# A change to a kernel

A Trainium2 kernel in raw Bass. Each change is traced through the code before it is run; then its result is given, and at the end why.

## The inputs

From the reference program:

~~~python
D_MODEL = 1024
BATCH = 1
SEQ = 1024
DEPTH = 1
D_MIX = D_MODEL
D_A = D_MIX // 2
D_B = D_MIX - D_A
CHUNK = 128
H_A = 4
HD_A = D_A // H_A
H_B = 4
HD_B = D_B // H_B
CONV_W = 31
D_FF = 4 * D_MODEL
IN_COLS = 2 * D_A + 2 * D_B
EPS = 1e-6
DEPTH_2 = 2
N_A_LAYERS = DEPTH_2 // 2
N_B_LAYERS = DEPTH_2 - N_A_LAYERS
QB = 128
DA_HEAD_DIM = 64
DA_HEADS = D_MODEL // (2 * DA_HEAD_DIM)
DA_QK = DA_HEADS * 2 * DA_HEAD_DIM
DA_V = DA_HEADS * 2 * DA_HEAD_DIM
DA_IN = 2 * DA_QK + DA_V + DA_V
LAMBDA_INIT = tuple(0.8 - 0.6 * math.exp(-0.3 * l) for l in range(N_A_LAYERS))
SB_HEAD_DIM = 64
SB_HEADS = D_MODEL // SB_HEAD_DIM
SB_W = SB_HEADS * SB_HEAD_DIM
SB_IN = SB_W + SB_W
ROPE_THETA = 500000.0
ROT_DIM = DA_HEAD_DIM // 4
RMS_EPS = 1e-6
_drawn_inputs = setup_inputs
def setup_inputs(seed=0):
    out = dict(first_inputs(seed))
    for name, value in second_inputs(seed + 1).items():
        if name != "x":
            out[name + "_2"] = value
    return out
def setup_inputs(seed=0):
    import zlib
    import numpy as np
    out = dict(_drawn_inputs(seed))
    spreads = {}
    factors = {'sgu_ln_g': 3.856,
     'sgu_ln_b': 8.0,
     'conv_ln_b': 4.939,
     'a_norm_2': 4.021,
     'a_q_norm_2': 8.0,
     'a_k_norm_2': 8.0,
     'a_lq1_2': 7.542,
     'a_lk1_2': 5.4,
     'a_lk2_2': 4.772,
     'a_subln_2': 6.245,
     'kv_norm_2': 7.005,
     'b_norm_2': 7.102}
    for name, (base, spread) in spreads.items():
        noise = np.random.default_rng([zlib.crc32(name.encode()), seed]).standard_normal(out[name].shape)
        drawn = base * np.exp(spread * noise) if base else spread * noise
        out[name] = __import__('jax').numpy.asarray(drawn.astype(out[name].dtype))
    for name, factor in factors.items():
        out[name] = (out[name] * factor).astype(out[name].dtype)
    return out
~~~

## The kernel

This version passes the check below. Parts that the changes do not touch are left out, as marked.

~~~python
import math
from contextlib import ExitStack
import concourse.bass as bass
from concourse import mybir
F32 = mybir.dt.float32
F16 = mybir.dt.float16
BF16 = mybir.dt.bfloat16
I32 = mybir.dt.int32
ALU = mybir.AluOpType
ACT = mybir.ActivationFunctionType
AX = mybir.AxisListType
P = 128
S = 1024
# ... lines 14 to 22 left out
ROWS = {"norm1": 0, "norm2": 8, "final_g": 16, "a_norm_2": 24, "kv_norm_2": 32, "b_norm_2": 40,
# ... lines 24 to 27 left out
NORM = {"norm1": 0, "norm2": 1, "a_norm_2": 3, "kv_norm_2": 4, "b_norm_2": 5}
# ... lines 29 to 31 left out
    def up(self, *key, by=1):
        self.n += by
        self.value[key] = self.n
        return self.sem, by
    def at(self, *key):
        return self.sem, self.value.get(key, 1)
# ... lines 38 to 40 left out
    def then_inc(self, sem, by):
        return self
# ... lines 43 to 45 left out
    def wait_ge(self, sem, value):
        if sem and self.passed.get(sem.name, 0) < value:
            self.passed[sem.name] = value
            if self.engine:
                self.engine.wait_ge(sem, value)
# ... lines 51 to 64 left out
    def tensor_tensor(self, *a):
        return self.engine.tensor_tensor(*a) if self.engine else Nothing()
# ... lines 67 to 89 left out
        self.turn, self.place, self.held, self.before, self.emptied = 0, {}, {}, {}, {}
# ... lines 91 to 104 left out
        up = signal.up(*mark)
# ... lines 106 to 120 left out
MEASURE, CONVERT = {}, {}
for _i in range(7, 38):
    if _i not in (28, 29):
        MEASURE[_i, 1], CONVERT[_i, 2] = _i + 2, _i + 2
for _i in (*range(7, 28), 30, 31, 32, 33, 35):
    del MEASURE[_i, 1], CONVERT[_i, 2]
for _j, _m, _c in ((7, None, (6, 7)), (8, (7, 2), (7, 3)), (9, (7, 7), (8, 1)),
# ... lines 128 to 135 left out
    if _m:
        MEASURE[_m] = _j
LOW = {(_i, _at + 1): _j for (_i, _at), _j in CONVERT.items() if (_i, _at) != (35, 8) and (_i, _at) != (30, 8)}
LOW[36, 1], LOW[31, 1] = 37, 32
SEVEN = range(9, 21, 2)
SECOND, SECOND_LOW = {(_i - 1, 7): _i for _i in SEVEN}, {(_i - 1, 8): _i for _i in SEVEN}
BOUNDED = (24, 25, 26, 27, 30)
def block_kernel(nc, A):
    ctx = ExitStack()
    with ctx:
# ... lines 146 to 148 left out
        def sig(name):
            if name not in signals:
                signals[name] = Signal(ctx.enter_context(nc.semaphore("s_" + name)))
            return signals[name]
        R0 = sb("R0", [P, 8192])
        R1 = sb("R1", [P, 8192])
        R2 = sb("R2", [P, 8192])
        R3 = sb("R3", [P, 4096 + 4 * (S + PAD)])
        RG = sb("RG", [P, 16384])
# ... lines 158 to 209 left out
        SUM = RG[:, 4096:5120].rearrange("p (k n) -> p k n", k=4)
# ... lines 211 to 215 left out
        def quarter(a, low, right):
            return a.rearrange("p (k n) -> p k n", k=8)[:, 4 * low:4 * low + 4, 256 * right:256 * right + 256]
        def seven_w(p, s):
            tile = seven_tile(s)
            return {1: quarter(tile, 0, 0), 2: quarter(tile, 1, 0), 3: seven_extra(s, 2), 4: quarter(tile, 1, 1),
                    5: seven_extra(s, 0), 6: seven_extra(s, 1), 7: quarter(tile, 0, 1)}[p]
# ... lines 222 to 229 left out
        def w_raw(i):
            return RG[:, 12288:16384] if i == 1 else RG[:, 0:4096]
# ... lines 232 to 249 left out
        def flat(name):
            a = A[{"norm1": "norm1_g", "norm2": "norm2_g"}.get(name, name)]
# ... lines 252 to 274 left out
        SQC = R0[:, 0:4096].rearrange("p (m n) -> p m n", m=4)
        tap_diagonals = R0[:, 4096:6144].rearrange("p (w q) -> p w q", w=16)
        gated_abs = R0[:, 6144:8192].bitcast(F16).rearrange("p (j n) -> p j n", j=8)
        gated_sums = mx[:, 16:24]
        MH = [a.bitcast(F16).rearrange("p (s k n) -> p s k n", s=2, k=4) for a in (R3[:, 0:4096], R2[:, 0:4096])]
        SQ3 = R3[:, 4096:8192].rearrange("p (k n) -> p k n", k=8)
        DGM = [OV[:, 512 * n:512 * n + 512].rearrange("p (t q) -> p t q", t=4) for n in range(2)]
        SQ2 = R2[:, 0:4096].rearrange("p (k n) -> p k n", k=8)
        SQ2n = R2[:, 4096:8192].rearrange("p (k n) -> p k n", k=8)
        FT = R2[:, 0:4096].rearrange("p (k n) -> p k n", k=4)
        FH = [R3[:, 4096 * i:4096 * i + 4096].bitcast(F16).rearrange("p (s k n) -> p s k n", s=2, k=4)
# ... lines 286 to 292 stand in the diff
        def seven_h(p, k, s):
            if p in (1, 2, 3):
                return h_rhs(k + (0, 4, 4)[p - 1], p // 3, s)
            if p == 6:
                return h_rhs(k, 1, s)
            return {4: T4H, 5: T1H, 7: T3H}[p][:, s, k, :]
        def sum_half(j, s):
            if j == 2:
                return HT[:, 4:8, 0, s, :, :].rearrange("p t k q -> p k t q")
            return {1: T1H, 3: T3H, 4: T4H}[j][:, s, :, :].rearrange("p k (t q) -> p k t q", t=4)
        def sum_raw(j):
            return {1: T1, 2: T2, 3: T3, 4: T4}[j].rearrange("p k (t q) -> p k t q", t=4)
        def squares_at(name, n, k, j=0):
            if name == "final":
                return SQF[n][:, j if k == 0 else 2 + 3 * j + (k - 1) % 3, :]
            if name == "norm2" and n == 0:
                return SQ3[:, k, :]
            return (SQ2, SQ2n)[n][:, k, :]
# ... lines 311 to 389 left out
        def tensor(e):
            full = sig("bank_full")
# ... lines 392 to 418 left out
            def bound(i):
                b = banks.take(("bound", i))
                e.wait_ge(*sig("w_peak").at(i))
                e.wait_ge(*banks.free(("bound", i)))
                e.matmul(b[:, 0:1], ones[:, :], w_col(i, 0), start=True, stop=True).then_inc(*full.up("bound", i))
            def feed(i, use):
                if CONVERT.get((i, use)) in BOUNDED:
                    bound(CONVERT[i, use])
            def h_ready(name, n):
                if name == "norm1":
                    return lambda k: sig("bank_dve").at("ht", n, k)
                return lambda k: sig("h_low").at(name, n, k)
# ... lines 431 to 630 left out
            for z, (n, c, mi) in enumerate(out_order):
                if z == 10:
                    sums("norm2", 0)
                if z == 11:
                    spread("norm2", 0)
                out_part(1, n, c, mi, range(3, 4) if z < 6 else range(4))
            def up(c):
                for z, (mi, n) in enumerate(half_first):
                    if c == 0 and z == 2:
                        spread("norm2", 1)
                    product_t(UP[c], mi, n, h_rhs, ("up", c, mi, n), ready=h_ready("norm2", n),
                              between=(lambda: sums("norm2", 1)) if (c, z) == (0, 1) else None)
            def up_seven(c):
                i = UP[c]
                for p in (1, 2, 6, 5, 7, 4, 3):
                    for m in range(2):
# ... lines 647 to 657 left out
                        if p in (5, 6, 7, 4):
                            e.wait_ge(*sig("t_low").at({5: 1, 6: 2, 7: 3, 4: 4}[p]))
# ... lines 660 to 867 left out
            for u in range(1, N + 2):
                if u == 1:
                    scores([3])
                elif 2 < u < N - 1:
                    if sb_groups[u + 1][0] < 4:
                        scores([u + 1])
                    elif u % 2:
# ... lines 875 to 931 left out
        def vector(e):
            full, step = sig("bank_full"), sig("dve_step")
            def measure(i):
                e.wait_ge(*sig("raw1" if i == 1 else "raw").at(i))
                e.tensor_reduce(w_col(i, 0), w_raw(i), AX.X, ALU.max,
                                apply_absolute_value=True).then_inc(*sig("w_peak").up(i))
# ... lines 938 to 942 left out
                e.tensor_scalar(inv.bitcast(I32), inv.bitcast(I32), EXPONENT, None,
                                ALU.bitwise_and).then_inc(*step.up())
                e.wait_ge(*step.last())
                return e.reciprocal(f, inv)
            def low_half(high, low, src, f):
                return e.scalar_tensor_tensor(low, src, f, high, ALU.mult, ALU.subtract)
            def seven_low(i, j):
                e.wait_ge(*sig("w_high").at(i, j))
                up = sig("weight").up(i) if j == 2 else sig("seven_low").up(i, j)
                if j == "tile":
                    low_half(seven_tile(0), seven_tile(1), w_raw(i), w_col(i, 2)).then_inc(*up)
# ... lines 954 to 959 stand in the diff
                    e.wait_ge(*full.at(*key))
                    power(w_inv(i), w_col(i, 2), banks.ap(key)[:, 0:1], key=key).then_inc(*sig("w_factor").up(i))
                    return
                e.wait_ge(*sig("w_top").at(i))
                power(w_inv(i), w_col(i, 2), w_col(i, 1), 12 if i in SEVEN else 14).then_inc(*sig("w_factor").up(i))
            def convert(i):
                factor(i)
                convert_low(i)
            def first_peak(j):
                e.wait_ge(*(sig("raw").at(0, 1) if j else sig("raw0").at(0, 0)))
                up = sig("w_peak").up(0) if j else step.up()
                e.tensor_reduce(w_col(0, j), w_raw(0)[:, 2048 * j:2048 * j + 2048], AX.X, ALU.max,
                                apply_absolute_value=True).then_inc(*up)
                if j == 0:
                    e.wait_ge(*step.last())
                    e.tensor_scalar(w_col(0, 0), w_col(0, 0), TINY, None, ALU.max).then_inc(*sig("w_peak").up(0, 0))
# ... lines 976 to 982 left out
                e.reciprocal(w_col(0, 2), w_inv(0)).then_inc(*sig("w_factor").up(0))
            def first_low(q):
                e.wait_ge(*sig("w_high").at(0, q))
                s, a = w_slot(0), 1024 * q
                low_half(s[:, a:a + 1024], s[:, 4096 + a:5120 + a], w_raw(0)[:, a:a + 1024], w_col(0, 2)).then_inc(
                    *(sig("weight").up(0) if q == 3 else sig("weight").up(0, q)))
            def convert_low(i):
                e.wait_ge(*sig("w_high").at(i))
                s = w_slot(i)
                low_half(s[:, 0:4096], s[:, 4096:8192], w_raw(i), w_col(i, 2)).then_inc(*sig("weight").up(i))
# ... lines 993 to 1005 stand in the diff
            def scale(i, inv, j=0):
                e.wait_ge(*sig("weight").at(i))
                e.tensor_tensor(w_scale(i, j), w_inv(i), inv, ALU.mult).then_inc(*sig("w_scale").up(i, j))
            def h_scale(i, norm):
                at = NORM[norm]
                scale(i, HINV[:, at:at + 1])
            def inverse(name, n):
                e.wait_ge(*sig("root").at(name, n))
                e.reciprocal(rs[:, 4 * n:4 * n + 4], st[:, 4 * n:4 * n + 4]).then_inc(*step.up())
            def diagonal(before, key, r):
# ... lines 1016 to 1021 left out
            def normalize(name, n, X, raw, ks=range(8)):
                e.wait_ge(*full.at("spread", name, n))
                b = banks.ap(("spread", name, n))
                for k in ks:
                    if name == "b_norm_2" and (k >= 4 or n):
                        e.wait_ge(*(sig("h_low").at(name, n, k - 4) if k >= 4 else sig("h_low").at(name, 0, k + 4)))
                    up = banks.empty([("spread", name, n)], sig("h_raw"), name, n, k) if k == 7 else sig("h_raw").up(name, n, k)
                    e.scalar_tensor_tensor(raw(k), X[:, k, cols512(n)], gain(name, k), b, ALU.mult, ALU.mult).then_inc(*up)
                    if k:
                        normalize_low(name, n, raw, k - 1)
                if k == 7:
                    normalize_low(name, n, raw, 7)
            def normalize_low(name, n, raw, k):
                e.wait_ge(*sig("h_high").at(name, n, k))
                e.tensor_tensor(HT[:, 4 * n:4 * n + 4, k // 4, 1, k % 4, :], tokens4(raw(k)), HT[:, 4 * n:4 * n + 4, k // 4, 0, k % 4, :],
                                ALU.subtract).then_inc(*sig("h_low").up(name, n, k))
            def residual(X, k, n, key, i, j=0):
# ... lines 1039 to 1041 left out
                e.scalar_tensor_tensor(x, banks.ap(key), w_scale(i, j), x, ALU.mult,
                                       ALU.add).then_inc(*banks.empty([key], sig("bank_dve"), *key))
            def bank_low(key, dst):
                e.wait_ge(*sig("bank_high").at(*key))
                e.scalar_tensor_tensor(dst, banks.ap(key), 2.0 ** -20, bank_high(key), ALU.mult,
                                       ALU.subtract).then_inc(*banks.empty([key], sig("bank_dve"), *key))
# ... lines 1048 to 1075 left out
            def tokens_low(n, k):
                key = ("ht", n, k)
                e.wait_ge(*sig("ht_high").at(n, k))
                e.scalar_tensor_tensor(HT[:, 4 * n:4 * n + 4, k // 4, 1, k % 4, :], tokens4(banks.ap(key)), gain("norm1", k),
                                       HT[:, 4 * n:4 * n + 4, k // 4, 0, k % 4, :], ALU.mult, ALU.subtract).then_inc(
# ... lines 1081 to 1111 left out
            def run_taps(k):
                for m, w in taps_order[taken[0]:taken[0] + k]:
                    first = turned_taps if m == 3 else 0
                    if w == first + 1:
                        e.wait_ge(*sig("glu").at(m, 1))
                        e.tensor_scalar(MIX[:, 4 + m, :], G[:, m, first:first + S], tap(first, m), gain("conv_b", m),
                                        ALU.mult, ALU.add).then_inc(*sig("conv_dve").up(m, first))
                    e.wait_ge(*sig("conv_dve").at(m, w - 1))
                    e.scalar_tensor_tensor(MIX[:, 4 + m, :], G[:, m, w:w + S], tap(w, m), MIX[:, 4 + m, :], ALU.mult,
                                           ALU.add).then_inc(*sig("conv_dve").up(m, w))
# ... lines 1122 to 1133 left out
            for j in range(3):
# ... lines 1135 to 1138 left out
                else:
                    e.scalar_tensor_tensor(bias_parts, bias_part, ident[0:3, j:j + 1], bias_parts, ALU.mult,
                                           ALU.add).then_inc(*step.up())
                if j < 2:
                    e.tensor_tensor(bias, bias, bias_part, ALU.subtract).then_inc(*step.up())
# ... lines 1144 to 1150 left out
            e.tensor_tensor(col(28), col(28), col(27), ALU.add).then_inc(*step.up())
# ... lines 1152 to 1183 left out
            e.tensor_tensor_reduce(LB0[:, 128:192], LB0[:, 128:192], LB0[:, 192:256], 1.0, 0.0, ALU.mult, ALU.add,
                                   lamt[:, 0:1])
            e.tensor_tensor_reduce(LB0[:, 256:320], LB0[:, 256:320], LB0[:, 320:384], 1.0, 0.0, ALU.mult, ALU.add,
                                   lamt[:, 1:2]).then_inc(*sig("lambda_sums").up())
            def attention_gains():
                e.wait_ge(*sig("lambda_exp").at())
                e.tensor_scalar(lamt[:, 4:5], lamt[:, 3:4], -LAM0, None, ALU.add).then_inc(*step.up())
                e.wait_ge(*step.last())
                e.tensor_tensor(lamt[:, 5:6], lamt[:, 4:5], lamt[:, 2:3], ALU.subtract).then_inc(*step.up())
# ... lines 1193 to 1217 left out
            for t in range(NT):
                e.wait_ge(*sig("v_stats").at(t))
                e.scalar_tensor_tensor(V[:, t, :], V[:, t, :], bna[:, t, 0:1], lng, ALU.subtract,
# ... lines 1221 to 1224 left out
            for t in range(NT):
                e.wait_ge(*sig("v_gain").at(t))
                e.wait_ge(*step.last())
                e.scalar_tensor_tensor(V[:, t, :], V[:, t, :], rs[:, 16 + t:17 + t], lnb, ALU.mult,
                                       ALU.add).then_inc(*sig("v_norm").up(t))
# ... lines 1230 to 1287 left out
            def out_residual(part, n, c, mi):
# ... lines 1289 to 1291 left out
                e.scalar_tensor_tensor(x, banks.ap(key), col(31 + c) if part else w_scale(4 + c), x, ALU.mult,
                                       ALU.add).then_inc(*banks.empty([key], sig("bank_dve"), *key))
# ... lines 1294 to 1325 left out
            for z, (n, c, mi) in enumerate(out_order):
                if mi == 0 and n == 0:
                    out_scale(1, c)
                if z == 10:
                    inverse("norm2", 0)
                    diagonal(None, ("norm2", 0), 0)
# ... lines 1332 to 1334 left out
                if 11 <= z < 15:
                    normalize("norm2", 0, XT, lambda k: SQ3[:, k, :], range(2 * z - 22, 2 * z - 20))
            def ff_square(c, z):
                mi, n = half_first[z]
                v = FT[:, mi, cols512(n)]
                e.wait_ge(*sig("bank_act").at("up", c, mi, n))
                e.tensor_tensor_reduce(v, v, v, 1.0, 0.0, ALU.mult, ALU.max,
                                       col(96 + 8 * (c % 2) + z)).then_inc(*sig("ff_square").up(c, z))
            def up(c):
                for z in range(8):
                    if c == 0 and z == 1:
                        inverse("norm2", 1)
                        diagonal(("norm2", 0), ("norm2", 1), 4)
# ... lines 1348 to 1355 stand in the diff
                        ff_square(c, y)
                e.wait_ge(*sig("ff_square").last())
                e.tensor_reduce(col(112 + c % 2), col(96 + 8 * (c % 2), 8), AX.X,
                                ALU.max).then_inc(*sig("ff_peak").up(c))
            def up_sum(c, p, m):
                mi, n = {2: (m, 0), 5: (2 + m, 1), 4: (2 + m, 0), 3: (m, 1)}[p]
                held = FT[:, mi, cols512(n)] if p != 5 else FT[:, mi, cols512(0)]
                key = ("up", c, 5, m) if p == 3 else ("up", c, p, m)
                e.wait_ge(*full.at("up", c, p, m))
                e.wait_ge(*sig("up_copy").at(c, {2: 1, 5: 7, 4: 7, 3: 6}[p], m))
                up = sig("up_sum").up(c, p, m) if p == 5 else banks.empty([key], sig("up_sum"), c, p, m)
                e.tensor_tensor(FT[:, mi, cols512(n)], banks.ap(key), held, ALU.add).then_inc(*up)
# ... lines 1368 to 1374 left out
            def up_seven(c):
                for g in range(14):
                    feed(UP[c], g + 1)
                    if g == 0:
                        h_scale(UP[c], "norm2")
# ... lines 1380 to 1382 left out
                        up_square(c, 2, g - 4)
                    if g in (8, 9):
                        up_sum(c, 5, g - 8)
                    if g in (10, 11):
                        up_sum(c, 4, g - 10)
                        up_square(c, 5, g - 10)
                    if g in (12, 13):
                        up_sum(c, 3, g - 12)
                        up_square(c, 4, g - 12)
                up_square(c, 3, 0)
                up_square(c, 3, 1)
# ... lines 1394 to 1399 stand in the diff
            def split_f(c):
                e.wait_ge(*sig("ff_top").at(c))
                power(col(59 + c % 2), col(114 + c % 2), col(121 + c % 2)).then_inc(*sig("ff_factor").up(c))
                for n in range(2):
                    e.wait_ge(*sig("f_high").at(c, n))
                    low_half(FH[c % 2][:, 0, :, cols512(n)], FH[c % 2][:, 1, :, cols512(n)], FT[:, :, cols512(n)],
                             col(114 + c % 2)).then_inc(*sig("f_low").up(c, n))
            def down(key, use):
                _, c, mi, n = key
                feed(DOWN[c], use)
                if use == 1:
# ... lines 1411 to 1428 left out
                e.wait_ge(*full.at("spread", "final_g", n))
                b = banks.ap(("spread", "final_g", n))
                for k in ks:
                    x = XT[:, k, cols512(n)]
                    up_ = banks.empty([("spread", "final_g", n)], sig("final_x"), n, k) if k == 7 else sig("final_x").up(n, k)
                    e.scalar_tensor_tensor(tokens4(x), tokens4(x), gain("final_g", k), tokens4(b), ALU.mult,
                                           ALU.mult).then_inc(*up_)
            up(0)
            split_f(0)
            up(1)
            e.wait_ge(*full.at("spread", "norm2", 1))
# ... lines 1440 to 1447 stand in the diff
                up_seven(c)
            for j, key in enumerate(ff_end[0]):
                if j == 3:
                    split_f(7)
                down(key, j + 1)
            for j, key in enumerate(ff_end[1]):
                down(key, j + 1)
            for j, key in enumerate(ff_end[2]):
                if j == 6:
                    final_factors(0)
                    diagonal(("norm2", 1), ("a_norm_2", 0), 8)
# ... lines 1459 to 1462 left out
            def qk_norm(u):
# ... lines 1464 to 1471 left out
                e.tensor_reduce(oss[:, 0:8], g3(sqb), AX.X, ALU.add).then_inc(*sig("qk_sum").up(u))
# ... lines 1473 to 1484 left out
            def qk_low(u):
                key = ("qt", u)
                e.wait_ge(*sig("qk_high").at(u))
                e.tensor_tensor(qk_dst(u, 1), banks.ap(key).rearrange("p (h q) -> p h q", h=4), qk_dst(u, 0),
                                ALU.subtract).then_inc(*banks.empty([key], sig("bank_dve"), *key))
# ... lines 1490 to 1519 left out
            for t in range(NT):
                if t == 0:
                    h_scale(28, "a_norm_2")
                    h_scale(29, "a_norm_2")
                    measure(30)
# ... lines 1525 to 1541 left out
            def finish_mean(bt4):
# ... lines 1543 to 1547 left out
                e.scalar_tensor_tensor(m, l1, EPS * P, m, ALU.mult, ALU.add).then_inc(*sig("o_mean").up(bt4))
# ... lines 1549 to 1579 left out
            for u in range(N + 4):
                if u < da_first:
                    top(u, (0, 1))
                elif u < N:
                    top(u, (0,))
                    top(u, (1,))
                if 1 <= u < N + 1:
# ... lines 1587 to 1597 left out
                    for x in range(n):
                        ax = a[:, w * x:w * x + w]
                        join = e.scalar_tensor_tensor(ax, a2[:, w * x:w * x + w], ro[:, x:x + 1], ax, ALU.mult, ALU.add)
                    join.then_inc(*sig("joined_a").up(v))
                if 3 <= u < N + 3 and da_groups[u - 3][1][-1] % 4 == 3:
# ... lines 1603 to 1611 left out
                    e.tensor_reduce(oss2[:, c0:c0 + 4], sqb.rearrange("p (h e) -> p h e", h=4), AX.X,
                                    ALU.add).then_inc(*sig("o_sum").up(i, g))
                if da_first <= u < da_first + 8:
                    j = u - da_first
                    e.wait_ge(*sig("raw").at(31))
                    e.tensor_reduce(col(112 + j), w_raw(31)[:, 512 * j:512 * j + 512], AX.X, ALU.max,
                                    apply_absolute_value=True).then_inc(*step.up())
                if u == da_first + 8:
                    e.wait_ge(*step.last())
                    e.tensor_reduce(w_col(31, 0), col(112, 8), AX.X, ALU.max).then_inc(*sig("w_peak").up(31))
# ... lines 1622 to 1663 left out
            for c in range(2):
                for z, (mi, n) in enumerate(half_first if c == 0 else tile_first):
# ... lines 1666 to 1668 left out
                    if c == 0 and z in (2, 3):
                        normalize("kv_norm_2", 1, X3, lambda k: SQ2n[:, k, :], range(4 * z - 8, 4 * z - 4))
# ... lines 1671 to 1699 left out
            measure(40)
# ... lines 1701 to 1724 left out
            for u in range(N + 3):
# ... lines 1726 to 1751 left out
                if u - 1 in sb_pieces:
                    s = w_slot(40)
                    e.wait_ge(*sig("w_high").at(40, u - 1))
                    low_half(piece(s, u - 1), piece(s[:, 4096:8192], u - 1), piece(w_raw(40), u - 1), w_col(40, 2)).then_inc(
# ... lines 1756 to 1759 left out
            for c in range(2):
                for t in range(NT):
# ... lines 1762 to 1770 left out
                    if (t, c) == (NT - 1, 1):
                        for x in range(2):
# ... lines 1773 to 1775 left out
                            e.scalar_tensor_tensor(h, banks.ap(key)[:, 0:256], cc, h, ALU.mult,
                                                   ALU.add).then_inc(*banks.empty([key], sig("bank_dve"), *key))
                    else:
                        e.wait_ge(*full.at("fo", t, c))
                        e.scalar_tensor_tensor(o, banks.ap(("fo", t, c)), cc, o, ALU.mult, ALU.add).then_inc(
                            *banks.empty([("fo", t, c)], sig("bank_dve"), "fo", t, c))
                    if (c, t) == (0, 1):
                        measure(41)
                    if (c, t) == (0, 3):
                        convert(41)
        def scalar(e):
            full = sig("bank_full")
            def convert(i):
# ... lines 1789 to 1798 left out
                e.activation(w_slot(i)[:, 0:4096], w_raw(i), ACT.Copy, scale=w_col(i, 2)).then_inc(*sig("w_high").up(i))
            def seven_high(i):
                e.wait_ge(*sig("w_factor").at(i))
                e.wait_ge(*full.at(*last_product.get(before_slot(i), ())))
                e.wait_ge(*sig("w_added").at(i, 0))
                e.activation(seven_extra(0, 0), SUM, ACT.Copy, scale=w_col(i, 2)).then_inc(*sig("w_high").up(i, 0))
                e.wait_ge(*sig("w_added").at(i, "tile"))
                e.activation(seven_tile(0), w_raw(i), ACT.Copy, scale=w_col(i, 2)).then_inc(*sig("w_high").up(i, "tile"))
            def seven_second(i):
                e.wait_ge(*sig("w_added").at(i, 1))
                e.activation(seven_extra(0, 1), SUM, ACT.Copy, scale=w_col(i, 2)).then_inc(*sig("w_high").up(i, 1))
                e.wait_ge(*sig("w_added").at(i, 2))
                e.activation(seven_extra(0, 2), quarter(w_raw(i), 1, 0), ACT.Copy, scale=w_col(i, 2)).then_inc(
                    *sig("w_high").up(i, 2))
            def feed(i, use):
                if (i, use) in CONVERT and CONVERT[i, use] in SEVEN:
                    seven_high(CONVERT[i, use])
                elif (i, use) in CONVERT:
                    convert(CONVERT[i, use])
                if (i, use) in SECOND:
                    seven_second(SECOND[i, use])
# ... lines 1820 to 1832 left out
            def normalize(name, n, raw, ks=range(8), ready=None):
                if ready:
                    e.wait_ge(*ready)
                for k in ks:
                    e.wait_ge(*sig("h_raw").at(name, n, k))
                    e.copy(HT[:, 4 * n:4 * n + 4, k // 4, 0, k % 4, :], tokens4(raw(k))).then_inc(*sig("h_high").up(name, n, k))
# ... lines 1839 to 1842 left out
            def total(i):
                e.wait_ge(*sig("raw1" if i == 1 else "raw").at(i))
# ... lines 1845 to 1851 left out
                e.activation(out, w_raw(i), ACT.Abs, accum_out=w_col(i, 0)).then_inc(*sig("w_sum").up(i))
# ... lines 1853 to 1882 left out
            def first_high(q):
                e.wait_ge(*sig("w_factor").at(0))
                a = 1024 * q
                e.activation(w_slot(0)[:, a:a + 1024], w_raw(0)[:, a:a + 1024], ACT.Copy, scale=w_col(0, 2)).then_inc(
# ... lines 1887 to 2004 left out
            for z, (n, c, mi) in enumerate(out_order):
                if z == 10:
                    root("norm2", 0)
                square("norm2", n, 4 * c + mi, XT, sig("bank_dve").at("out", 1, n, c, mi))
                if 11 <= z < 15:
                    normalize("norm2", 0, lambda k: SQ3[:, k, :], range(2 * z - 22, 2 * z - 20))
            def ff_relu(c, z):
# ... lines 2012 to 2017 left out
                else:
                    e.wait_ge(*sig("h_low").at("norm2", 0, 7))
                e.activation(FT[:, mi, cols512(n)], banks.ap(key), ACT.Relu, scale=w_scale(UP[c])).then_inc(
                    *banks.empty([key], sig("bank_act"), *key))
            def up(c):
                for z in range(8):
                    if c == 0 and z == 1:
                        root("norm2", 1)
                    if c == 0 and z in (2, 3):
                        normalize("norm2", 1, lambda k: SQ2n[:, k, :], range(4 * z - 8, 4 * z - 4))
                    feed(UP[c], z + 1)
                    for y in range(z + 1) if c == 0 and z == 3 else [z] if c or z > 3 else []:
# ... lines 2030 to 2037 stand in the diff
                e.wait_ge(*sig("f_low").at(c - 1, 1))
                up = banks.empty([("up", c, 1, m)], sig("up_copy"), c, p, m) if p == 7 else sig("up_copy").up(c, p, m)
                e.copy(FT[:, mi, cols512(n)], banks.ap(("up", c, 1, m))).then_inc(*up)
            def up_relu(c, p):
                mi, n = {2: (0, 0), 5: (2, 1), 4: (2, 0), 3: (0, 1)}[p]
                v = FT[:, mi:mi + 2, cols512(n)]
                e.wait_ge(*sig("up_sum").at(c, p, 1))
                if p == 5:
                    e.wait_ge(*sig("up_sum").at(c, p, 1))
                e.wait_ge(*sig("w_scale").at(UP[c], 0))
# ... lines 2048 to 2059 left out
                    if g == 10:
                        up_relu(c, 5)
                    if g == 12:
                        up_relu(c, 4)
                up_relu(c, 3)
            def sum_high(j):
                if j == 3:
                    e.wait_ge(*full.at("spread", "mix", 1, 3))
                    e.wait_ge(*sig("v_norm").at(NT - 1))
                    e.wait_ge(*full.at("sgu", 3, 1))
                if j == 1:
# ... lines 2071 to 2084 stand in the diff
                                 scale=col(114 + c % 2)).then_inc(*sig("f_high").up(c, n))
            def final_roots(n):
                c = 4 * n
                e.wait_ge(*full.at("sums", "final", n))
                e.activation(st[:, c:c + 4], banks.ap(("sums", "final", n))[:, 0:4], ACT.Sqrt, bias=epst[:, 0:1],
                             scale=1.0 / D).then_inc(*sig("final_root").up(n))
                e.wait_ge(*sig("bank_dve").at("final", n))
                e.activation(st[:, 8 + c:12 + c], st[:, 16 + c:20 + c], ACT.Sqrt, bias=epst[:, 0:1],
                             scale=1.0 / D).then_inc(*sig("final_root2").up(n))
            def final_h(n, ks):
                normalize("a_norm_2", n, lambda k: SQF[n][:, k, :], ks, full.at("up", 7, 3, 1))
            up(0)
            split_f(0)
# ... lines 2098 to 2105 stand in the diff
                up_seven(c)
            for j, key in enumerate(ff_end[0]):
                if j == 2:
                    split_f(7)
                feed(DOWN[6], j + 1)
            e.wait_ge(*sig("final_gains").at())
            for j, key in enumerate(ff_end[1]):
                feed(DOWN[7], j + 1)
                square("final", 0, j, XT, sig("bank_dve").at(*key))
            for j, key in enumerate(ff_end[2]):
                if j == 6:
# ... lines 2117 to 2136 left out
            def qk_high(u):
                e.wait_ge(*full.at("qt", u))
                which, c, t = qk_units[u]
                if which:
                    e.wait_ge(*sig("h_low").at("a_norm_2", 1, 7))
# ... lines 2142 to 2265 left out
            for c in range(2):
                for z, (mi, n) in enumerate(half_first if c == 0 else tile_first):
                    if c == 0 and z == 1:
                        root("kv_norm_2", 1)
                    if c == 0 and z in (2, 3):
                        normalize("kv_norm_2", 1, lambda k: SQ2n[:, k, :], range(4 * z - 8, 4 * z - 4),
# ... lines 2272 to 2276 left out
            for t in range(NT):
                for c in range(2):
                    feed(34 + c, t + 1)
                    if (t, c) == (0, 0):
                        e.wait_ge(*sig("h_low").at("kv_norm_2", 1, 7))
# ... lines 2282 to 2297 left out
            e.wait_ge(*sig("h_low").at("b_norm_2", 1, 7))
# ... lines 2299 to 2329 left out
            for u in range(N + 4):
# ... lines 2331 to 2365 left out
                if u in sb_pieces:
                    e.wait_ge(*sig("w_factor").at(40))
                    e.wait_ge(*full.at(*last_product.get(39, ())))
                    e.activation(piece(w_slot(40), u), piece(w_raw(40), u), ACT.Copy, scale=w_col(40, 2)).then_inc(
# ... lines 2370 to 2378 left out
                    e.copy(OUT[t][:, cols512(c)], banks.ap(key)).then_inc(*banks.empty([key], sig("bank_act"), *key))
                    if (c, t) == (0, 3):
                        convert(41)
        def gpsimd(e):
            def across(top, peak):
                return e.partition_all_reduce(top, peak, P, bass.bass_isa.ReduceOp.max)
            def measure(i):
                if i in BOUNDED:
                    return
                e.wait_ge(*sig("w_peak").at(i))
                across(w_col(i, 1), w_col(i, 0)).then_inc(*sig("w_top").up(i))
# ... lines 2390 to 2447 stand in the diff
                    if k > 1:
                        e.wait_ge(*sig("square_sum_0" if j == 0 and name == "final" else "square_sum").at(name, n, k - 1))
                    if k:
                        acc = squares_at(name, n, 0, j)
                        e.tensor_tensor(acc, acc, squares_at(name, n, k, j), ALU.add).then_inc(
                            *sig("square_sum_0" if j == 0 and name == "final" else "square_sum").up(name, n, k))
            e.wait_ge(*sig("gain_peak").at())
            across(scl[:, 12:18], scl[:, 6:12]).then_inc(*sig("gain_top").up("norms"))
            across(scl[:, 26:28], scl[:, 24:26]).then_inc(*sig("gain_top").up("conv"))
            e.wait_ge(*sig("w_peak").at(0))
            across(col(78, 2), col(72, 2)).then_inc(*sig("w_top").up(0))
            for i in range(1, 6):
                total(i)
            e.wait_ge(*sig("gated_peak").at())
            across(col(90), col(86)).then_inc(*sig("gated_top").up())
            total(6)
            for n in range(2):
                for k in range(8):
                    add_square("norm2", n, k)
            total(7)
            def up(c):
                for z in range(8 if c < 2 else 14):
# ... lines 2470 to 2480 stand in the diff
                    feed(DOWN[c - 2], j + 1)
                up(c)
            for j, key in enumerate(ff_end[0]):
                feed(DOWN[6], j + 1)
            for j, key in enumerate(ff_end[1]):
                feed(DOWN[7], j + 1)
                add_square("final", 0, j)
            for j, key in enumerate(ff_end[2]):
                feed(DOWN[key[1]], j % 8 + 9)
                if j >= 8:
                    add_square("final", 1, j - 8)
            g3 = lambda a: a.rearrange("p (g d) -> p g d", g=8)
            for u, (which, c, t) in enumerate(qk_units):
# ... lines 2494 to 2504 left out
                e.tensor_tensor(r3(1)[:, :, 8:16], g3(q)[:, :, 0:8], sn, ALU.mult).then_inc(*sig("pool_step").up())
                e.wait_ge(*sig("pool_step").last())
                e.tensor_tensor(g3(q)[:, :, 0:16], r3(0), r3(1), ALU.add).then_inc(*sig("rotated").up(u))
# ... lines 2508 to 2523 left out
            measure(31)
# ... lines 2525 to 2539 left out
            measure(40)
# ... lines 2541 to 2543 left out
            measure(41)
        def sync(e):
            def load(i):
                name = "raw1" if i == 1 else "raw"
                if i > 1:
                    e.wait_ge(*sig("weight").at(0 if i == 2 else i - 1))
                if i == 31:
                    e.wait_ge(*sig("bank_full").at("ta", 3, 0))
                    e.wait_ge(*sig("joined_a").at(2))
                e.dma_start(w_raw(i).rearrange("p (k n) -> p k n", k=4 if w_wide(i) else 8),
                            w_source(i)).then_inc(*sig(name).up(i, by=16))
            for t in range(NT):
                if t == 4:
                    for j in range(2):
                        e.dma_start(w_raw(0)[:, 2048 * j:2048 * j + 2048].rearrange("p (k n) -> p k n", k=4),
                                    w_source(0)[:, 4 * j:4 * j + 4, :]).then_inc(
                            *(sig("raw").up(0, 1, by=16) if j else sig("raw0").up(0, 0, by=16)))
# ... lines 2561 to 2577 left out
            e.wait_ge(*sig("bank_full").at("za", len(da_groups) - 1, 1))
# ... lines 2579 to 2582 left out
            e.wait_ge(*sig("bank_full").at("zb", len(sb_groups) - 1))
# ... lines 2584 to 2660 left out
~~~

## The check

Each version is built for the chip and then run in the instruction-level simulator with its race detector on. The run must end, and the outputs must be finite and agree with the reference within bounds. A version can fail by a data race, a semaphore race, a deadlock, NaN or inf, wrong values, a read of memory that it has not written, or a refusal by the build. The simulator fills memory that was never written with NaN and refuses most reads of bytes that still belong to an earlier tile. The race detector takes semaphore waits and drains, with what follows from them, as order. Queue order serves between TensorE's matmuls and transposes, except in the row-tile case below; on another engine it does not order a compute instruction's write after an earlier compute instruction's read, whatever the distance. It also counts as data races, when nothing orders them, two engines on one PSUM bank and 32-partition quadrant, reads included; two matmuls from different row tiles of one tiling mode into one bank and quadrant; and two Pool instructions in which different Q7 cores both read or both write the same 16 partitions, the cores being counted from each operand's start partition. A wait on an engine's compute instruction covers its earlier compute instructions. Most reads of SBUF or PSUM bytes last written under another tensor's name are refused, padding included.

## Change 1, to the kernel above

~~~diff
--- before.py
+++ after.py
@@ -286,7 +286,7 @@
               for i in range(2)]
         SQF = [SQ2n, SQ1]
         raw_half = [SQ3, SQ2n]
-        T1, T2, T3, T4 = SQ3[:, 0:4, :], SQ2n[:, 4:8, :], SQ2n[:, 0:4, :], SQ3[:, 4:8, :]
+        T1, T2, T3, T4 = SQ3[:, 0:4, :], SQ3[:, 0:4, :], SQ2n[:, 0:4, :], SQ3[:, 4:8, :]
         T3H = OV[:, 0:2048].bitcast(F16).rearrange("p (s k n) -> p s k n", s=2, k=4)
         T1H = R2[:, 4096:6144].bitcast(F16).rearrange("p (s k n) -> p s k n", s=2, k=4)
         T4H = R2[:, 6144:8192].bitcast(F16).rearrange("p (s k n) -> p s k n", s=2, k=4)
@@ -954,6 +954,25 @@
                 else:
                     src = quarter(w_raw(i), 1, 0) if j == 2 else SUM
                     low_half(seven_extra(0, j), seven_extra(1, j), src, w_col(i, 2)).then_inc(*up)
+            def first_sum(i):
+                e.wait_ge(*sig("raw").at(i))
+                if i == 9:
+                    e.wait_ge(*full.at("up", 0, 3, 1))
+                e.tensor_tensor(SUM, quarter(w_raw(i), 0, 1), quarter(w_raw(i), 1, 1), ALU.add).then_inc(
+                    *sig("w_added").up(i, 0))
+            def third_sum(i):
+                e.wait_ge(*sig("w_peak").at(i))
+                e.wait_ge(*sig("w_added").at(i, 0))
+                a21 = quarter(w_raw(i), 0, 1)
+                e.tensor_tensor(a21, quarter(w_raw(i), 0, 0), a21, ALU.subtract).then_inc(*sig("w_added").up(i, "tile"))
+            def second_sum(i):
+                e.wait_ge(*sig("seven_low").at(i, 0))
+                e.tensor_tensor(SUM, SUM, quarter(w_raw(i), 0, 0), ALU.subtract).then_inc(*sig("w_added").up(i, 1))
+            def fourth_sum(i):
+                e.wait_ge(*sig("seven_low").at(i, "tile"))
+                e.wait_ge(*sig("w_added").at(i, 1))
+                a12 = quarter(w_raw(i), 1, 0)
+                e.tensor_tensor(a12, a12, SUM, ALU.subtract).then_inc(*sig("w_added").up(i, 2))
             def factor(i):
                 if i in BOUNDED:
                     key = ("bound", i)
@@ -993,13 +1012,19 @@
             def feed(i, use):
                 if (i, use) in LOW and LOW[i, use] in SEVEN:
                     seven_low(LOW[i, use], 0)
+                    second_sum(LOW[i, use])
                     seven_low(LOW[i, use], "tile")
+                    fourth_sum(LOW[i, use])
                 elif (i, use) in LOW:
                     convert_low(LOW[i, use])
                 if (i, use) in SECOND_LOW:
                     seven_low(SECOND_LOW[i, use], 1)
                     seven_low(SECOND_LOW[i, use], 2)
-                if (i, use) in MEASURE:
+                if (i, use) in MEASURE and MEASURE[i, use] in SEVEN:
+                    first_sum(MEASURE[i, use])
+                    measure(MEASURE[i, use])
+                    third_sum(MEASURE[i, use])
+                elif (i, use) in MEASURE:
                     measure(MEASURE[i, use])
                 if (i, use) in CONVERT:
                     factor(CONVERT[i, use])
@@ -1348,8 +1373,12 @@
                     if c == 0 and z in (2, 3):
                         normalize("norm2", 1, XT, lambda k: SQ2n[:, k, :], range(4 * z - 8, 4 * z - 4))
                     feed(UP[c], z + 1)
-                    if c == 1 and z in (4, 5):
-                        sum_low((3, 1)[z - 4])
+                    if c == 0 and z in (5, 6):
+                        token_sum({5: 1, 6: 3}[z])
+                    if c == 1 and z in (1, 2, 5):
+                        sum_low({1: 3, 2: 1, 5: 4}[z])
+                    if c == 1 and z in (2, 3):
+                        token_sum({2: 2, 3: 4}[z])
                     if z == 0:
                         h_scale(UP[c], "norm2")
                     for y in range(z + 1) if c == 0 and z == 3 else [z] if c or z > 3 else []:
@@ -1394,6 +1423,17 @@
                 e.wait_ge(*sig("ff_square").last())
                 e.tensor_reduce(col(112 + c % 2), col(96 + 8 * (c % 2), 8), AX.X,
                                 ALU.max).then_inc(*sig("ff_peak").up(c))
+            def token_sum(j):
+                B22 = SQ2n[:, 4:8, :]
+                out, a, b = {1: (T1, T3, T1), 3: (T3, B22, T3), 2: (T2, B22, T1), 4: (T4, T4, T2)}[j]
+                if j in (2, 3):
+                    e.wait_ge(*sig("t_added").at(1))
+                if j == 2:
+                    e.wait_ge(*sig("t_low").at(1))
+                if j == 4:
+                    e.wait_ge(*sig("t_added").at(2))
+                e.wait_ge(*sig("h_low").at("norm2", 1, 7))
+                e.tensor_tensor(out, a, b, ALU.subtract).then_inc(*sig("t_added").up(j))
             def sum_low(j):
                 e.wait_ge(*sig("t_high").at(j))
                 e.tensor_tensor(sum_half(j, 1), sum_raw(j), sum_half(j, 0), ALU.subtract).then_inc(*sig("t_low").up(j))
@@ -1440,8 +1480,8 @@
             e.tensor_tensor(cols[:, 24:32], cols[:, 24:32], cols[:, 16:24], ALU.mult).then_inc(*sig("final_gains").up())
             for c in range(2, 8):
                 for j, key in enumerate(ff_middle[c]):
-                    if c == 2 and j in (3, 4):
-                        sum_low(2 * j - 4)
+                    if c == 2 and j == 1:
+                        sum_low(2)
                     if j == (6 if c == 2 else 3):
                         split_f(c - 1)
                     down(key, j + 1)
@@ -2030,8 +2070,8 @@
                         ff_relu(c, y)
                     if c == 0 and z == 4:
                         total(7)
-                    if c == 1 and z in (3, 4):
-                        sum_high((3, 1)[z - 3])
+                    if c == 1 and z in (0, 1, 4):
+                        sum_high({0: 3, 1: 1, 4: 4}[z])
             def up_copy(c, p, m):
                 mi, n = {1: (m, 0), 6: (m, 1), 7: (2 + m, 0)}[p]
                 e.wait_ge(*full.at("up", c, p, m))
@@ -2071,14 +2111,12 @@
                     e.wait_ge(*sig("t_low").at(3))
                 if j == 2:
                     e.wait_ge(*full.at("up", 1, 3, 1))
-                if j == 4:
-                    e.wait_ge(*sig("t_low").at(2))
                 e.wait_ge(*sig("t_added").at(j))
                 e.copy(sum_half(j, 0), sum_raw(j)).then_inc(*sig("t_high").up(j))
             def split_f(c):
                 e.wait_ge(*sig("ff_factor").at(c))
                 if c == 1:
-                    e.wait_ge(*sig("t_low").at(4))
+                    e.wait_ge(*sig("t_low").at(2))
                 e.wait_ge(*(full.at("down", c - 2, 7, 1) if c > 1 else full.at("out", 1, 1, 1, 3)))
                 for n in range(2):
                     e.activation(FH[c % 2][:, 0, :, cols512(n)], FT[:, :, cols512(n)], ACT.Copy,
@@ -2098,8 +2136,8 @@
             up(1)
             for c in range(2, 8):
                 for j, key in enumerate(ff_middle[c]):
-                    if c == 2 and j in (1, 3):
-                        sum_high(j + 1)
+                    if c == 2 and j == 0:
+                        sum_high(2)
                     if j == (5 if c == 2 else 2):
                         split_f(c - 1)
                     feed(DOWN[c - 2], j + 1)
@@ -2390,58 +2428,9 @@
             def total(i):
                 e.wait_ge(*sig("w_sum").at(i))
                 across(w_col(i, 1), w_col(i, 0)).then_inc(*sig("w_top").up(i))
-            def first_sum(i):
-                e.wait_ge(*sig("raw").at(i))
-                if i == 9:
-                    e.wait_ge(*sig("bank_full").at("up", 0, 3, 1))
-                raw = w_raw(i)
-                for x in range(0, 4, 2):
-                    up = sig("w_added").up(i, 0) if x else sig("pool_step").up()
-                    e.tensor_tensor(SUM[:, x:x + 2, :], quarter(raw, 0, 1)[:, x:x + 2, :],
-                                    quarter(raw, 1, 1)[:, x:x + 2, :], ALU.add).then_inc(*up)
-            def third_sum(i):
-                e.wait_ge(*sig("w_peak").at(i))
-                e.wait_ge(*sig("w_added").at(i, 0))
-                raw = w_raw(i)
-                for x in range(0, 4, 2):
-                    up = sig("w_added").up(i, "tile") if x else sig("pool_step").up()
-                    a21 = quarter(raw, 0, 1)[:, x:x + 2, :]
-                    e.tensor_tensor(a21, quarter(raw, 0, 0)[:, x:x + 2, :], a21, ALU.subtract).then_inc(*up)
-            def second_sums(i):
-                e.wait_ge(*sig("seven_low").at(i, 0))
-                raw = w_raw(i)
-                for x in range(0, 4, 2):
-                    up = sig("w_added").up(i, 1) if x else sig("pool_step").up()
-                    e.tensor_tensor(SUM[:, x:x + 2, :], SUM[:, x:x + 2, :], quarter(raw, 0, 0)[:, x:x + 2, :],
-                                    ALU.subtract).then_inc(*up)
-                e.wait_ge(*sig("seven_low").at(i, "tile"))
-                e.wait_ge(*sig("w_added").at(i, 1))
-                for x in range(0, 4, 2):
-                    up = sig("w_added").up(i, 2) if x else sig("pool_step").up()
-                    a12 = quarter(raw, 1, 0)[:, x:x + 2, :]
-                    e.tensor_tensor(a12, a12, SUM[:, x:x + 2, :], ALU.subtract).then_inc(*up)
-            def token_sum(j):
-                out, a, b = {1: (T1, T3, T1), 3: (T3, T2, T3), 2: (T2, T2, T1), 4: (T4, T4, T2)}[j]
-                if j == 2:
-                    e.wait_ge(*sig("t_added").at(1))
-                    e.wait_ge(*sig("t_added").at(3))
-                if j == 4:
-                    e.wait_ge(*sig("t_added").at(2))
-                if j == 3:
-                    e.wait_ge(*sig("t_added").at(1))
-                e.wait_ge(*sig("h_low").at("norm2", 1, 7))
-                for k in range(4):
-                    up = sig("t_added").up(j) if k == 3 else sig("pool_step").up()
-                    e.tensor_tensor(out[:, k, :], a[:, k, :], b[:, k, :], ALU.subtract).then_inc(*up)
             def feed(i, use):
-                if (i, use) in MEASURE and MEASURE[i, use] in SEVEN:
-                    first_sum(MEASURE[i, use])
                 if (i, use) in MEASURE:
                     measure(MEASURE[i, use])
-                if (i, use) in MEASURE and MEASURE[i, use] in SEVEN:
-                    third_sum(MEASURE[i, use])
-                if (i, use) in SECOND:
-                    second_sums(SECOND[i, use])
             def add_square(name, n, k):
                 for j in range(2 if name == "final" else 1):
                     e.wait_ge(*sig("square").at(name, n, k, j))
@@ -2470,11 +2459,7 @@
                     feed(UP[c], z + 1)
                 e.wait_ge(*sig("ff_peak").at(c))
                 across(col(121 + c % 2), col(112 + c % 2)).then_inc(*sig("ff_top").up(c))
-            token_sum(1)
-            token_sum(3)
-            token_sum(2)
             up(0)
-            token_sum(4)
             up(1)
             for c in range(2, 8):
                 for j, key in enumerate(ff_middle[c]):
~~~

### Trace

1. The hunks, in order.
- T2 moves from `SQ2n[:, 4:8, :]` to `SQ3[:, 0:4, :]`, the bytes of T1.
- The vector program gains `first_sum`, `third_sum`, `second_sum`, `fourth_sum` on `SUM` and `w_raw` (semaphores `w_added`, `seven_low`, `w_peak`, `raw`).
- Vector `feed` calls them at LOW and MEASURE keys.
- Vector `up` gains `token_sum` 1 and 3 (c=0, z=5, 6), 2 and 4 (c=1, z=2, 3), and `sum_low` 3, 1, 4 (c=1, z=1, 2, 5).
- Vector `token_sum` is added (`t_added`).
- `sum_low(2)` runs at c=2, j=1.
- Scalar runs `sum_high` 3, 1, 4 at z=0, 1, 4.
- Scalar `sum_high(4)` loses a wait, and `split_f(1)` waits on `t_low(2)`.
- Scalar runs `sum_high(2)` at c=2, j=0.
- Pool loses all the sums, both in `feed` and around `up(0)`.

2. Byte map. SQ3 is R3[4096:8192] and SQ2n is R2[4096:8192]. T1 and T2 are R3[4096:6144], T4 is R3[6144:8192], T3 is R2[4096:6144] (also T1H), and B22 is R2[6144:8192] (also T4H). T3H is OV[0:2048]. FH[1] is R3[4096:8192], so it covers T1, T2 and T4.

3. Are the formulas kept? Formerly T2 held the raw second half of SQ2n, which is now named B22. The results are T1=T3−T1, T3=B22−T3, T2=B22−T1new and T4=T4−T2new, the same four as the removed table. `(T2, B22, T1)` writes exactly over its own second input, element for element, with no shifted overlap. The values agree.

4. Does `token_sum(2)` destroy T1 too early? T1 is read by `sum_high(1)` on scalar and by `sum_low(1)` on vector. The new code has `if j == 2: e.wait_ge(*sig("t_low").at(1))`, and `sum_low(1)` itself waits for `t_high(1)`. Both reads precede the write. The read of the new T1 is covered by `t_added(1)`. The write of T3 by `token_sum(3)` follows the read in `token_sum(1)` through the same `t_added(1)`.

5. Inputs of `token_sum(1)` at c=0, z=5. `e.wait_ge(*sig("h_low").at("norm2", 1, 7))` is met by `normalize` at z=3 of the same loop. Each `normalize_low` waits for `h_high`, so the scalar copies of the raw halves are finished as well. The n=0 increments come earlier on the same engine and semaphore, so SQ3 is written too.

6. Semaphore values. `t_added` rises in the order 1, 3, 2, 4, so its values are 1→1, 3→2, 2→3, 4→4. `t_high` rises on scalar as 3, 1, 4, 2. `t_low` rises as 3→1, 1→2, 4→3, 2→4. Each of the three has a single incrementing engine, so no wait can be met by a different increment.

7. T1H over T3: `sum_high(1)` waits for `t_low(3)`. That comes after `token_sum(1)`, `token_sum(3)`, `sum_high(3)` and `sum_low(3)`, the whole set of T3 readers. Closed by that wait.

T4H over B22: the old `t_low(2)` wait protected T2 values, which no longer live there. B22 is read by `token_sum(3)` and `token_sum(2)`. `sum_high(4)` waits for `t_added(4)`=4, which follows both. The removed wait is not needed.

8. FH[1] over T1, T2 and T4: `split_f(1)` waits for `t_low(2)`=4. It is the last of the four, so `sum_low(4)` (value 3) is behind it. The read of T2 by `token_sum(4)` is earlier on vector as well. `split_f(0)` uses R3[0:4096] and does not meet them.

9. T3H in OV is now written at c=1, z=0 instead of z=3. The explicit waits (`spread mix 1 3`, `v_norm`, `sgu 3 1`) stay. Just before it, scalar runs `ff_relu(1, 0)`, whose bank wait (left out) belongs to a tensor product of `up(1)`, so earlier tensor reads lie behind it. Other users of OV are in omitted lines; none printed conflicts.

10. Deadlock walk through `up(1)`.
- Scalar z=0: `sum_high(3)` needs `t_added`=2, from vector at c=0, z=6.
- Vector z=1: `sum_low(3)` needs scalar z=0.
- Scalar z=1: `sum_high(1)` needs vector z=1.
- Vector z=2: `sum_low(1)` needs scalar z=1, then `token_sum(2)`.
- Vector z=3: `convert_low(8)` needs scalar z=2, then `token_sum(4)`.
- Scalar z=4: `sum_high(4)` needs vector z=3.
- Vector z=5: `sum_low(4)` needs scalar z=4.

At c=2, scalar j=0 runs `sum_high(2)` before `feed`, needing `full("up", 1, 3, 1)` and `t_added`=3. Vector runs `factor(9)` at j=0 and `sum_low(2)` at j=1. Every arrow points backward, so there is no cycle.

11. Weight sums, first trip i=9. MEASURE[7, 7]=9 fires at c=1, z=6. `first_sum(9)` waits for `raw(9)`, whose load waits for `weight(8)`; `convert_low(8)` came at (7, 4), earlier on vector. `measure(9)` waited on the same load already, so no new stall cycle arises. `third_sum` overwrites quarter (0, 1) after `w_peak(9)` and `w_added(9, 0)`, hence after both reads of it.

CONVERT[8, 1]=9: scalar `seven_high` reads `SUM`, then the tile after `w_added(9, "tile")`. LOW[8, 2]=9: `seven_low(9, 0)` waits for `w_high(9, 0)`, so scalar has left `SUM`. `second_sum` waits for `seven_low(9, 0)` and rewrites `SUM`. `seven_low(9, "tile")` waits for `w_high` of the tile, so scalar is done with `w_raw`. `fourth_sum` waits for that low half and for `w_added(9, 1)`, then rewrites quarter (1, 0).

At use 7, `seven_second` reads both with `w_added` waits, and at use 8 the low halves wait for `w_high`. Could the earlier second and fourth sums harm a reader? The only readers between uses 2 and 7 are the ones just listed, and all are finished.

12. Next trip and last, i=11 and i=19. `first_sum(11)` writes `SUM`. Vector has already passed `w_high(9, 2)` in `seven_low(9, 2)`, which covers scalar's `SUM` read for (9, 1), and `raw(11)` comes behind `weight(10)`, which covers the vector reads. `load(i+1)` waits for `weight(i)`, raised by `seven_low(i, 2)` after `fourth_sum(i)`. After i=19, a scalar conversion waits for a vector `w_factor` issued later than `fourth_sum(19)`.

13. Legality and removed Pool work. The operands are fp32 SBUF views [128, 4, 256] or [128, 4, 512], all starting at partition 0. The Trainium skill's page on VectorE warns of a hang for inputs starting in different quadrants, which does not occur, and says that same-engine read-after-write needs a semaphore. Every such pair here has one.

Pool keeps `measure`, which waits for `w_peak`; its `add_square` and `across` calls have their own waits. `pool_step` loses increments, but its waits use `last()`, computed from what remains. No other engine waits on it in the printed lines.

14. Weighing. No fault was found. The riskiest access is `token_sum(2)` writing T2 over T1, closed by `e.wait_ge(*sig("t_low").at(1))`. Next is T4H over B22, closed by `t_added(4)`. What remains uncertain is other OV users and slot overlaps in omitted lines. The forecast is a pass.

Verdict before the run: it passes the check (chance of passing: 88 in 100).

### Result

The version passed the check. It also gave the right result on a Trainium2 chip.

## Why change 1 passed

A near version failed with a data race:

~~~text
RaceCondition: Single-core race (core 0)
READ(R2) without proper synchronization with prior op WRITE(R2) which is Activation instruction #210, but this READ is only synchronized with Activation instructions through #206.
Prior Instruction I-605 : ACT TensorCopy wait:S[s_t_added]>=4 out=[dt.float16@R2_set+12288:[[16384, 128], [1, 2048]]] in=[dt.float32@R3_set+6144:[[8312, 128], [1, 2048]]]  update:S[s_t_high]++1
Current Instruction I-614 : ACT TensorCopy out=[dt.float16@R0_set+8192:[[16384, 128], [128, 4], [2048, 4], [1, 128]]] in=[dt.float32@R2_set+6144:[[8192, 128], [1, 2048]]]  update:S[s_t_high]++1
~~~

From that version to this one (the hunks that bear on the fault; 2 others are left out):

~~~diff
--- before.py
+++ after.py
@@ -287,5 +287,5 @@
         SQF = [SQ2n, SQ1]
         raw_half = [SQ3, SQ2n]
-        T1, T2, T3, T4 = SQ3[:, 0:4, :], SQ2n[:, 4:8, :], SQ2n[:, 0:4, :], SQ3[:, 4:8, :]
+        T1, T2, T3, T4 = SQ3[:, 0:4, :], SQ3[:, 0:4, :], SQ2n[:, 0:4, :], SQ3[:, 4:8, :]
         T3H = OV[:, 0:2048].bitcast(F16).rearrange("p (s k n) -> p s k n", s=2, k=4)
         T1H = R2[:, 4096:6144].bitcast(F16).rearrange("p (s k n) -> p s k n", s=2, k=4)
@@ -1425,9 +1425,10 @@
                                 ALU.max).then_inc(*sig("ff_peak").up(c))
             def token_sum(j):
-                out, a, b = {1: (T1, T3, T1), 3: (T3, T2, T3), 2: (T2, T2, T1), 4: (T4, T4, T2)}[j]
+                B22 = SQ2n[:, 4:8, :]
+                out, a, b = {1: (T1, T3, T1), 3: (T3, B22, T3), 2: (T2, B22, T1), 4: (T4, T4, T2)}[j]
                 if j in (2, 3):
                     e.wait_ge(*sig("t_added").at(1))
                 if j == 2:
-                    e.wait_ge(*sig("t_added").at(3))
+                    e.wait_ge(*sig("t_low").at(1))
                 if j == 4:
                     e.wait_ge(*sig("t_added").at(2))
@@ -2111,7 +2112,4 @@
                 if j == 2:
                     e.wait_ge(*full.at("up", 1, 3, 1))
-                if j == 4:
-                    e.wait_ge(*sig("t_low").at(1))
-                    e.wait_ge(*sig("t_added").at(2))
                 e.wait_ge(*sig("t_added").at(j))
                 e.copy(sum_half(j, 0), sum_raw(j)).then_inc(*sig("t_high").up(j))
~~~

The weakest place is the storage under `T4H = R2[:, 6144:8192]`. `sum_high(4)` writes there and is issued before `sum_high(2)`, so nothing that `sum_high(2)` still needs may lie there.

The near version kept `T2` at `SQ2n[:, 4:8, :]`, the same bytes. Its message shows I-605 reading `R3_set+6144` (T4) and writing fp16 at `R2_set+12288`, which is fp32 element 6144. I-614 then reads `R2_set+6144` (T2) and writes `R0_set+8192`. Its `sum_high(4)` waited for `t_low(1)` and `t_added(2)`, neither of which waits for `sum_high(2)` to read T2. The detector reported the missing order; adding only order between these two would have left T2 overwritten (not run).

The passing version puts T2 in `SQ3[:, 0:4, :]`. Of the bytes that the sums read, only the raw `B22` remains under T4H; its readers `token_sum(3)` and `token_sum(2)` precede `t_added(4)`, for which `sum_high(4)` waits. T2 now covers T1, whose last readers are ordered by `e.wait_ge(*sig("t_low").at(1))`. The kernel before the change ran `sum_high(2)` first and guarded T4H with `t_low(2)`.

The deciding rule, from the message and the check together: queue order on ScalarE does not order these accesses. The chip run was correct.

The trace in hindsight. The forecast was right. Step 7 decided it: it saw that the removed `t_low(2)` wait guarded T2 values that no longer lie under T4H, and that `t_added(4)` covers both readers of B22. Step 4 closed the new overlap of T2 with T1. Recounted: `t_added` order 1, 3, 2, 4; `t_low` order 3, 1, 4, 2, with `t_low(2)`=4. Step 9 rested on left-out lines for the bank wait and for other users of OV, and step 13 on the unprinted `last()`. The pass settles, for this simulated run and the one chip run, the doubt over OV and slot overlaps.

To carry over. When an intermediate moves to other storage and conversions are reordered, list who still needs the bytes under each conversion's output at its new place, and find the wait that covers those readers, on the same engine too.
